# A change to a kernel

A Trainium2 kernel in Tile for eight cores. Each change is traced through the code before it is run; then its result is given, and at the end why.

## The inputs

From the reference program:

~~~python
D_MODEL = 1024
BATCH = 1
SEQ = 256
DEPTH = 2
D_FF = 2816
CHUNK = 128
A_GROUPS = 4
A_GROUP_CH = 128
A_HALF = A_GROUPS * A_GROUP_CH
N_HEADS = 8
HEAD_DIM = 64
ATT_W = N_HEADS * HEAD_DIM
IDX_HEADS = 8
IDX_DIM = 64
TOPK_MAX = 256
Q_BLOCK = 128
ROPE_THETA = 10000.0
EPS = 1e-6
SPLIT_SIZES = (A_HALF, A_HALF, ATT_W, ATT_W, ATT_W, IDX_HEADS * IDX_DIM, IDX_DIM, IDX_HEADS, D_MODEL, D_MODEL)
SPLIT_POINTS = tuple(int(v) for v in np.cumsum(SPLIT_SIZES)[:-1])
N_IN = int(sum(SPLIT_SIZES))
kernel_name = "hybrid_gmlp_dsa_macaron"
_drawn_inputs = setup_float32
def setup_float32(seed: int = 0) -> dict:
    key = jax.random.key(0)
    ks = jax.random.split(key, 20)
    f32 = jnp.float32
    def nrm(k, shape, scale):
        return jax.random.normal(k, shape, f32) * scale
    def gain(k, shape):
        return 1.0 + 0.05 * jax.random.normal(k, shape, f32)
    return {
        "x": jax.random.normal(ks[0], (BATCH, SEQ, D_MODEL), f32),
        "ffn1_norm": gain(ks[1], (DEPTH, D_MODEL)),
        "ffn1_w_gu": nrm(ks[2], (DEPTH, D_MODEL, 2 * D_FF), D_MODEL ** -0.5),
        "ffn1_w_down": nrm(ks[3], (DEPTH, D_FF, D_MODEL), D_FF ** -0.5),
        "mix_norm": gain(ks[4], (DEPTH, D_MODEL)),
        "w_in": nrm(ks[5], (DEPTH, D_MODEL, N_IN), D_MODEL ** -0.5),
        "b_gate": nrm(ks[6], (DEPTH, 2 * D_MODEL), 0.02),
        "gmlp_ln_g": gain(ks[7], (DEPTH, A_HALF)),
        "gmlp_ln_b": nrm(ks[8], (DEPTH, A_HALF), 0.02),
        "gmlp_w_s": nrm(ks[9], (DEPTH, A_GROUPS, CHUNK, CHUNK), 0.5 * CHUNK ** -0.5),
        "gmlp_b_s": 1.0 + 0.1 * jax.random.normal(ks[10], (DEPTH, A_GROUPS, CHUNK), f32),
        "w_pa": nrm(ks[11], (DEPTH, A_HALF, D_MODEL), A_HALF ** -0.5),
        "w_pb": nrm(ks[12], (DEPTH, ATT_W, D_MODEL), ATT_W ** -0.5),
        "w_out": nrm(ks[13], (DEPTH, D_MODEL, D_MODEL), D_MODEL ** -0.5),
        "ffn2_norm": gain(ks[14], (DEPTH, D_MODEL)),
        "ffn2_w_gu": nrm(ks[15], (DEPTH, D_MODEL, 2 * D_FF), D_MODEL ** -0.5),
        "ffn2_w_down": nrm(ks[16], (DEPTH, D_FF, D_MODEL), D_FF ** -0.5),
        "final_norm": gain(ks[17], (D_MODEL,)),
    }
def setup_float32(seed=0):
    import zlib
    import numpy as np
    out = dict(_drawn_inputs(seed))
    spreads = {}
    factors = {'b_gate': 8.0, 'gmlp_ln_g': 5.261, 'gmlp_ln_b': 8.0}
    for name, (base, spread) in spreads.items():
        noise = np.random.default_rng([zlib.crc32(name.encode()), seed]).standard_normal(out[name].shape)
        drawn = base * np.exp(spread * noise) if base else spread * noise
        out[name] = __import__('jax').numpy.asarray(drawn.astype(out[name].dtype))
    for name, factor in factors.items():
        out[name] = (out[name] * factor).astype(out[name].dtype)
    return out
def setup_inputs():
    return {k: jnp.asarray(v).astype(jnp.bfloat16) for k, v in setup_float32(0).items()}
~~~

## The kernel

This version passes the check below.

~~~python
from contextlib import ExitStack
import numpy as np
import ml_dtypes
from concourse import bass, mybir
BF = mybir.dt.bfloat16
F32 = mybir.dt.float32
AF = mybir.ActivationFunctionType
OP = mybir.AluOpType
AX = mybir.AxisListType
ALL = [list(range(8))]
C8 = ("core_a", "core_b", "hbm")
C4 = ("core_a", "core_b")
D, T, L, FF = 1024, 256, 2, 2816
FS = FF // 8
NEG = -1.0e30
SENT = -3.0e38
EPS = 1e-6
ATT = 64 ** -0.5
MT = [(0, 128), (128, 128), (256, 96)]
GC = 0.7978845608028654
GK = 0.044715
def input_shard_spec():
    return {
        "mix_norm": (None, C8),
        "ffn2_norm": (None, C8),
        "final_norm": (C8,),
        "ffn1_w_down": (None, C8, None),
        "ffn2_w_down": (None, C8, None),
        "gmlp_ln_g": (None, C8),
        "gmlp_ln_b": (None, C8),
        "gmlp_w_s": (None, C4, None, None),
        "gmlp_b_s": (None, C4, None),
        "w_pa": (None, None, C8),
        "w_pb": (None, None, C8),
        "w_out": (None, None, C8),
    }
def _tables():
    bf = ml_dtypes.bfloat16
    p = np.arange(128)
    t = np.arange(T, dtype=np.float64)
    inv = 10000.0 ** (-(2.0 * (p % 32)) / 64.0)
    ang = inv[:, None] * t[None, :]
    cos = np.cos(ang)
    sin = np.sin(ang) * np.where((p % 64) < 32, -1.0, 1.0)[:, None]
    ident = np.eye(128)
    sel = np.zeros((128, 2, 8))
    for g in range(2):
        sel[p, g, g * 4 + p // 32] = 1.0
    cf = np.concatenate([cos, sin], axis=1).astype(np.float32)
    perm = np.zeros((128, 128))
    swap = (p // 64) * 64 + ((p % 64) + 32) % 64
    perm[swap, p] = 1.0
    delta = (p[:, None] % 32 == np.arange(32)[None, :]).astype(np.float64)
    tril = np.tril(np.ones((128, 128)))
    rep = np.zeros((128, 128))
    rep[p % 32, p] = 1.0
    ones = np.tile(np.array([[1.0 / D, 4.0 / D]]), (128, 1))
    cb = np.concatenate([ident, perm, delta, ones, tril, -rep, sel.reshape(128, 16)], axis=1).astype(bf)
    s = np.arange(T)
    cz = np.zeros((8, 32, T), bf)
    for r in range(8):
        tok = np.concatenate([c * 128 + r * 16 + np.arange(16) for c in range(2)])
        cz[r] = np.where(s[None, :] <= tok[:, None], 0.0, NEG).astype(bf)
    return cf, cb, cz
def kernel(tc, ins, outs):
    nc = tc.nc
    PE, DVE, ACT, POOL, SP = nc.tensor, nc.vector, nc.scalar, nc.gpsimd, nc.sync
    cf_np, cb_np, cz_np = _tables()
    cf_d = nc.inline_tensor(cf_np, name="cf_tab")
    cb_d = nc.inline_tensor(cb_np, name="cb_tab")
    cz_d = nc.inline_tensor(cz_np, name="cz_tab")
    out = outs[0]
    pid_sp = SP.partition_id()
    pid_p = POOL.partition_id()
    pid_v = DVE.partition_id()
    ET = mybir.EngineType
    with ExitStack() as es:
        P = es.enter_context(tc.sbuf_pool(name="persist", bufs=1))
        WP = es.enter_context(tc.sbuf_pool(name="wts", bufs=2))
        W2 = es.enter_context(tc.sbuf_pool(name="work", bufs=2))
        PS = es.enter_context(tc.psum_pool(name="ps", bufs=2))
        es.enter_context(tc.manual_schedule(engines={ET.PE, ET.DVE, ET.Activation, ET.Pool, ET.SP}))
        def dep(inst, on):
            tc.add_manual_dep(inst.ins, on.ins.name, mybir.DependencyInfo(
                mybir.DependencyClass.Sync, mybir.DependencyReason.DATA), reason="pace")
        queue = []
        key = [None]
        def enq(cost, o, i, **kw):
            queue.append((cost, o, i, kw, key[0]))
        def need(*k):
            while any(q[4] == k for q in queue):
                pump(.01)
        def pump(budget, after=None):
            while queue and budget > 0:
                c, o, i, kw, _ = queue.pop(0)
                q = SP.dma_start(o, i, **kw)
                if after is not None:
                    dep(q, after)
                budget -= c
        wgu, wd, mw = {}, {}, [{} for _ in range(L)]
        def plan_gu(f, l, parts=(0, 1), step=2):
            if (f, l) not in wgu:
                wgu[f, l] = WP.tile([128, 8, 2, FS], BF, name="wgu")
            t = wgu[f, l]
            key[0] = ("gu", f, l)
            src = ins[f"ffn{f}_w_gu"][l].rearrange("(k p) (g c) -> p k g c", p=128, g=2)
            for q in parts:
                for kh in range(0, 8, step):
                    enq(.275 * step, t[:, kh:kh + step, q, :], src[:, kh:kh + step, q, bass.ds(pid_sp * FS, FS)])
        def plan_d(f, l, parts=(0, 1, 2)):
            if (f, l) not in wd:
                wd[f, l] = WP.tile([128, 3, D], BF, name="wd")
            t = wd[f, l]
            key[0] = ("d", f, l)
            src = ins[f"ffn{f}_w_down"][l]
            for j in parts:
                o, m = MT[j]
                enq(0.75, t[0:m, j, :], src[o:o + m, :])
        def w1(l, nm, shape, dt=BF):
            t = WP.tile(shape, dt, name=nm, bufs=1)
            mw[l][nm] = t
            key[0] = (nm, l)
            return t
        def plan_qk1(l):
            wi = ins["w_in"][l].rearrange("(k p) n -> p k n", p=128)
            t = w1(l, "qk1", [128, 8, 128])
            enq(.75, t[:, :, 0:64], wi[:, :, bass.ds(pid_sp * 64 + 2560, 64)])
            enq(.75, t[:, :, 64:128], wi[:, :, 3072:3136])
        def plan_wi(l):
            wi = ins["w_in"][l].rearrange("(k p) n -> p k n", p=128)
            t = w1(l, "wi", [128, 8, 8])
            enq(.45, t[:], wi[:, :, 3136:3144])
        def plan_qk2(l):
            wi = ins["w_in"][l].rearrange("(k p) n -> p k n", p=128)
            t = w1(l, "qk2", [128, 8, 128])
            enq(.75, t[:, :, 0:64], wi[:, :, bass.ds(pid_sp * 64 + 1024, 64)])
            enq(.75, t[:, :, 64:128], wi[:, :, bass.ds(pid_sp * 64 + 1536, 64)])
        def plan_vvu(l):
            wi = ins["w_in"][l].rearrange("(k p) n -> p k n", p=128)
            t = w1(l, "vvu", [128, 8, 192])
            enq(.75, t[:, :, 0:64], wi[:, :, bass.ds(pid_sp * 64 + 512, 64)])
            enq(.75, t[:, :, 64:128], wi[:, :, bass.ds(pid_sp * 64, 64)])
            enq(.75, t[:, :, 128:192], wi[:, :, bass.ds(pid_sp * 64 + 2048, 64)])
        def plan_g(l):
            wi = ins["w_in"][l].rearrange("(k p) n -> p k n", p=128)
            t = w1(l, "g", [128, 8, 2, 128])
            for j in range(2):
                for k in range(0, 8, 4):
                    enq(.75, t[:, k:k + 4, j, :], wi[:, k:k + 4, bass.ds(pid_sp * 128 + 3144 + j * 1024, 128)])
        def plan_small(l, pid=None):
            pid = pid_sp if pid is None else pid
            t = w1(l, "ws", [128, 128])
            enq(.2, t[:], ins["gmlp_w_s"][l, 0])
            t = w1(l, "bs", [128, 1])
            enq(.06, t[:], ins["gmlp_b_s"][l].rearrange("o p -> p o"), allow_slow_non_contiguous=True)
            t = w1(l, "lng", [128, 2, 64])
            enq(.1, t[:, 0, :], ins["gmlp_ln_g"][l:l + 1, :].broadcast_to([128, 64]))
            enq(.1, t[:, 1, :], ins["gmlp_ln_b"][l:l + 1, :].broadcast_to([128, 64]))
            t = w1(l, "bg", [128, 2])
            enq(.06, t[:], ins["b_gate"][l].rearrange("(j c) -> c j", j=2)[bass.ds(pid * 128, 128), :], allow_slow_non_contiguous=True)
        def plan_mix3(l):
            pa = w1(l, "pa", [64, 8, 128])
            enq(.75, pa[:], ins["w_pa"][l].rearrange("(r p) n -> p r n", p=64))
            pb = w1(l, "pb", [64, 8, 128])
            enq(.75, pb[:], ins["w_pb"][l].rearrange("(r p) n -> p r n", p=64))
            wo = w1(l, "wo", [128, 8, 128])
            wos = ins["w_out"][l].rearrange("(r p) n -> p r n", p=128)
            for k in range(0, 8, 4):
                enq(.75, wo[:, k:k + 4], wos[:, k:k + 4])
        xin = P.tile([128, 2, D], BF, name="xin")
        cb = P.tile([128, cb_np.shape[1]], BF, name="cb")
        identb, permb = cb[:, 0:128], cb[:, 128:256]
        delta32, onesb, trilb, nrepb = cb[:, 256:288], cb[:, 288:290], cb[:, 290:418], cb[:, 418:546]
        sel = cb[:, 546:562].rearrange("p (g h) -> p g h", g=2)
        g0 = P.tile([8, 128], BF, name="g0")
        SP.dma_start(xin[:, 0, :], ins["x"][0, 0:128, :])
        SP.dma_start(cb[:, 0:128], cb_d[:, 0:128])
        SP.dma_start(g0[:], ins["ffn1_norm"][0].rearrange("(k p) -> k p", p=128))
        SP.dma_start(xin[:, 1, :], ins["x"][0, 128:256, :])
        SP.dma_start(cb[:, 128:562], cb_d[:, 128:562])
        plan_d(1, 0, (0,))
        pump(99)
        plan_gu(1, 0)
        pump(99)
        plan_d(1, 0, (1, 2))
        pump(99)
        xown = P.tile([128, 2, 128], BF, name="xown")
        SP.dma_start(xown[:], ins["x"][0].rearrange("(c p) f -> p c f", p=128)[:, :, bass.ds(pid_sp * 128, 128)])
        gains = P.tile([128, 7], BF, name="gains")
        cf = P.tile([128, cf_np.shape[1]], F32, name="cf")
        cosT, sinT = cf[:, 0:256], cf[:, 256:512]
        identf = P.tile([128, 128], F32, name="identf")
        czb = P.tile([32, T], BF, name="czb")
        plan_qk1(0)
        plan_wi(0)
        key[0] = None
        enq(.8, cf[:], cf_d[:, :])
        enq(.1, czb[:], cz_d[bass.ds(pid_sp, 1), :, :].rearrange("o p s -> (o p) s"))
        plan_qk2(0)
        pump(99)
        plan_vvu(0)
        warm_t = P.tile([128, 512], BF, name="warm")
        POOL.memset(warm_t[:], 0.0)
        warm_p = PS.tile([128, 512], F32, name="w", bufs=1)
        mhalf = P.tile([128, 2], F32, name="mhalf")
        qscale = P.tile([128, 1], F32, name="qscale")
        DVE.memset(qscale[0:64], -ATT)
        DVE.memset(qscale[64:128], 1.0)
        early_t = P.tile([1, 16], BF, name="early")
        DVE.tensor_copy(early_t[:], warm_t[0:1, bass.ds(pid_v * 16, 16)])
        DVE.memset(mhalf[:], -0.5)
        hids = [P.tile([128, 384], BF, name=f"hid{h}") for h in range(2)]
        for t in hids:
            POOL.memset(t[:, FS:384], 0.0)
        gainf = P.tile([128, 7], F32, name="gainf")
        gainh = P.tile([128, 7], F32, name="gainh")
        xT = P.tile([128, 2, 128], F32, name="xT")
        xTg = P.tile([128, 2, 128], F32, name="xTg")
        xgt = [P.tile([128, 8, 128], BF, name=f"xg{i}") for i in range(4)]
        NX = 6 * L
        ssg = [P.tile([128, 8, 1], F32, name=f"ssg{i}") for i in range(NX)]
        rst = [P.tile([128, 8, 128], BF, name=f"rs{i}") for i in range(4)]
        qx = P.tile([128, 8, 2, 16], BF, name="qx")
        qxa = P.tile([128, 8, 2, 16], BF, name="qxa")
        kag = P.tile([128, 8, T], BF, name="kag")
        vag = P.tile([128, 8, 128], BF, name="vag")
        lst = P.tile([128, 8, 4], F32, name="lst")
        uag = P.tile([64, 8, T], BF, name="uag")
        oag = [P.tile([64, 8, 4, 32], BF, name=f"oag{g}") for g in range(2)]
        zag = [P.tile([128, 8, 128], BF, name=f"zag{h}") for h in range(2)]
        shared = xgt + ssg + rst + [qx, qxa, kag, vag, lst, uag] + oag + zag
        nex = 2 * NX + 4 * L + L * 10
        cc = es.enter_context(tc.collective(
            replica_groups=ALL, sems=nex, shared_outs=[t[:] for t in shared]))
        sems = list(cc.sems)
        def bcast(dst, src, dst_tile, repeat=None, rearrange=None, sizes=None):
            s = sems.pop(0)
            inc = cc.remote_dma_broadcast_einops(dst, src, remote_sem=s, repeat=repeat, rearrange=rearrange, sizes=sizes)
            cc.wait_inc(s, inc, acquire=[dst_tile[:]])
        act = ACT.activation
        cnt = [0]
        def warm(n, cols=512, after=None):
            for _ in range(n):
                i = PE.matmul(warm_p[:, 0:cols], warm_t[:, 0:128], warm_t[:, 0:cols], start=True, stop=True)
                if after is not None:
                    dep(i, after)
        def publish(h, ps, half, gi, final=False):
            o = Src()
            o.n = cnt[0]
            cnt[0] += 1
            o.x = xgt[o.n % 4]
            gs = gainh if half else gainf
            coef = 0.5 if half else 1.0
            o.x4 = 0 if gi in (2, 3, 6) else 1
            xb = W2.tile([128, 128], BF, name="xb", bufs=3)
            o.xb = DVE.scalar_tensor_tensor(xb[:], ps[:], gs[:, gi:gi + 1], xTg[:, h, :], OP.mult, OP.add)
            if final:
                pt = PS.tile([128, 128], BF, name="c")
                PE.transpose(pt[:], xb[:], identb)
            else:
                bcast(o.x[:], xb[:], o.x, repeat="R p f -> S p R f")
            DVE.scalar_tensor_tensor(xT[:, h, :], ps[:], coef, xT[:, h, :], OP.mult, OP.add)
            o.sq = W2.tile([128, 128], BF, name="sq")
            act(o.sq[:], xT[:, h, :], AF.Square)
            if final:
                xb = W2.tile([128, 128], BF, name="xbT", bufs=2)
                DVE.tensor_copy(xb[:], pt[:])
                bcast(o.x[:], xb[:], o.x, repeat="R p f -> S p R f")
            return o
        def publish2(o):
            p1 = PS.tile([128, 1], F32, name="c")
            PE.matmul(p1[:], o.sq[:], onesb[:, o.x4:o.x4 + 1], start=True, stop=True)
            ss = W2.tile([128, 1], F32, name="ss", bufs=3)
            DVE.tensor_scalar(ss[:], p1[:], (4.0 if o.x4 else 1.0) * EPS / 8, None, OP.add)
            n = o.n
            bcast(ssg[n][:], ss[:], ssg[n], repeat="R p f -> S p R f")
            def ssq():
                v = W2.tile([128, 1], F32, name="v", bufs=3)
                DVE.tensor_reduce(v[:], ssg[n][:, :, 0], AX.X, OP.add)
                return v
            o.ssq = ssq
        def regain(gnext):
            act(xTg[:], xT[:], AF.Copy, scale=gainf[:, gnext:gnext + 1])
        class Src:
            pass
        def rstd(o):
            v = o.ssq()
            r = W2.tile([128, 1], F32, name="r", bufs=4)
            POOL.tensor_tensor(r[:], v[:], mhalf[:, 0:1], OP.pow)
            return r
        def rbc(r, dst):
            ps = PS.tile([128, 128], F32, name="c")
            PE.matmul(ps[:], r[:].broadcast_to([128, 128]), identf, start=True, stop=True)
            act(dst, ps[:], AF.Copy)
        def ffn(f, l, S, gi, ri, final=False, pump0=0, pump1=(0, 0, 0), first=None, post=lambda: None, post2=None):
            wg, w_d = wgu[f, l], wd[f, l]
            need("gu", f, l)
            st8 = [Src(), Src()]
            def dgr(h):
                o = st8[h]
                o.dg = W2.tile([128, 128], BF, name="dgr")
                DVE.tensor_scalar(o.dg[:], identb, o.r[:], o.r[:], OP.mult, OP.mult)
            def gmm(h):
                o = st8[h]
                o.pg = PS.tile([128, FS], F32, name="a")
                for k in range(8):
                    i = PE.matmul(o.pg[:], S[h].x[:, k, :], wg[:, k, 0, :], start=k == 0, stop=k == 7)
                    if k == 0:
                        first = i
                return first
            def umm(h, tag="b"):
                o = st8[h]
                o.pu = PS.tile([128, FS], F32, name=tag, bufs=1 if tag == "b" else 2)
                for k in range(8):
                    i = PE.matmul(o.pu[:], S[h].x[:, k, :], wg[:, k, 1, :], start=k == 0, stop=k == 7)
                return i
            def gate(h):
                o = st8[h]
                th = W2.tile([128, FS], BF, name="th")
                act(th[:], o.pg[:], AF.Tanh, scale=o.r[:])
                o.a = W2.tile([128, FS], F32, name="a")
                DVE.scalar_tensor_tensor(o.a[:], th[:], 1.0, o.pg[:], OP.add, OP.mult)
            def hid(h):
                o = st8[h]
                DVE.tensor_tensor(hids[h][:, 0:FS], o.pu[:], o.a[:], OP.mult)
            def tr(h, eng):
                o = st8[h]
                pt = PS.tile([128, 3, 128], F32, name="c")
                for j in range(3):
                    PE.matmul(pt[:, j, :], hids[h][:, j * 128:j * 128 + 128], o.dg[:], start=True, stop=True)
                o.hT = W2.tile([128, 3, 128], BF, name="hT")
                if eng is ACT:
                    act(o.hT[:], pt[:], AF.Copy)
                else:
                    DVE.tensor_copy(o.hT[:], pt[:])
            def down(h, q):
                o = st8[h]
                if q == 0:
                    o.st = W2.tile([128, 8, 128], BF, name="st")
                for fts, tag in (((0, 1, 2, 3), "d"),) if q == 0 else (((4, 5), "d"), ((6, 7), "c")):
                    pd = PS.tile([128, len(fts), 128], F32, name=tag)
                    for fi, ft in enumerate(fts):
                        for j, (c0, m) in enumerate(MT):
                            i = PE.matmul(pd[:, fi, :], w_d[0:m, j, ft * 128:ft * 128 + 128], o.hT[0:m, j, :], start=j == 0, stop=j == 2)
                    if tag == "c" or q == 0:
                        act(o.st[:, fts[0]:fts[-1] + 1, :], pd[:], AF.Copy)
                    else:
                        DVE.tensor_copy(o.st[:, fts[0]:fts[-1] + 1, :], pd[:])
                if q == 1:
                    rr = rst[(ri * 2 + h) % 4]
                    bcast(rr[:], o.st[:], rr, rearrange="R p S f -> S p R f")
                return i
            def summ(h):
                rr = rst[(ri * 2 + h) % 4]
                ps = PS.tile([128, 128], F32, name="c")
                for k in range(8):
                    i = PE.matmul(ps[:], identb, rr[:, k, :], start=k == 0, stop=k == 7)
                o = publish(h, ps, False, gi, final)
                o.last = i
                return o
            st8[0].r = rstd(S[0])
            i = gmm(0)
            if not first:
                publish2(S[1])
            pump(pump0, i)
            if first:
                st8[1].r = rstd(S[1])
                gmm(1)
                pool_loads()
                gate(0)
                dgr(0)
                umm(0)
                hid(0)
                gate(1)
                dgr(1)
                umm(1, "d")
                tr(0, ACT)
                first()
            else:
                umm(0)
                gate(0)
                dgr(0)
                st8[1].r = rstd(S[1])
                regain(gi)
                gmm(1)
                hid(0)
                tr(0, ACT)
                gate(1)
                umm(1)
                dgr(1)
            need("d", f, l)
            down(0, 0)
            hid(1)
            tr(1, DVE)
            down(0, 1)
            i = down(1, 0)
            pump(pump1[0], i)
            i = down(1, 1)
            pump(pump1[1], i)
            post()
            if not post2:
                warm(2)
            o0 = summ(0)
            if final:
                publish2(o0)
            pump(pump1[2], o0.last)
            warm(1)
            o1 = summ(1)
            if not final:
                publish2(o0)
            if post2:
                post2()
            return [o0, o1]
        def swap_w(l):
            m = mw[l]
            m["qk1s"] = WP.tile([128, 8, 128], BF, name="qk1s", bufs=1)
            sw = m["qk1s"][:].rearrange("p k (b h c) -> p (k b) h c", b=2, h=2)
            so = m["qk1"][:].rearrange("p k (b h c) -> p (k b) h c", b=2, h=2)
            for q in range(2):
                DVE.tensor_copy(sw[:, :, q, :], so[:, :, 1 - q, :])
        def setup(l):
            m = mw[l]
            for nm in ("ws", "bs", "lng", "bg"):
                need(nm, l)
            wm = W2.tile([128, 128], BF, name="wm")
            rs = W2.tile([128, 1], F32, name="rs")
            DVE.scalar_tensor_tensor(wm[:], m["ws"][:], 1.0, trilb, OP.mult, OP.mult, accum_out=rs[:])
            pw = PS.tile([128, 128], BF, name="c")
            PE.transpose(pw[:], wm[:], identb)
            m["wsT"] = WP.tile([128, 128], BF, name="wsT", bufs=1)
            act(m["wsT"][:], pw[:], AF.Copy)
            m["bgf"] = WP.tile([128, 2], F32, name="bgf", bufs=1)
            DVE.tensor_scalar(m["bgf"][:], m["bg"][:], 0.5, None, OP.mult)
            DVE.tensor_scalar(rs[:], rs[:], 0.5, None, OP.mult)
            bsf = W2.tile([128, 1], F32, name="bsf")
            DVE.tensor_scalar(bsf[:], m["bs"][:], 0.5, None, OP.mult)
            m["gf"] = WP.tile([128, 64], F32, name="gf", bufs=1)
            DVE.tensor_scalar(m["gf"][:], m["lng"][:, 0, :], 0.5, None, OP.mult)
            m["bt"] = WP.tile([128, 64], F32, name="bt", bufs=1)
            DVE.tensor_scalar(m["bt"][:], m["lng"][:, 1, :], rs[:], bsf[:], OP.mult, OP.add)
        def mixer(l, S, gi, pumps):
            m = mw[l]
            R1 = W2.tile([128, 2, 128], BF, name="R1", bufs=1)
            QK = W2.tile([128, 2, 128], BF, name="QK", bufs=1)
            rb = W2.tile([128, 2, 128], F32, name="rb", bufs=1)
            hown = W2.tile([128, 8, 4, 2, 16], BF, name="hown", bufs=1)
            vt = W2.tile([128, 2, 64], BF, name="vt", bufs=1)
            ls = W2.tile([128, 2, 2], F32, name="ls", bufs=1)
            gx, gx2, yy = (W2.tile([128, 2, 128], F32, name=n_, bufs=1) for n_ in ("gx", "gx2", "yy"))
            G1, B1 = (W2.tile([128, 2, 64], F32, name=n_, bufs=1) for n_ in ("G1", "B1"))
            r = [None] * 2
            def mm8(w, h, tag="a"):
                pa = PS.tile([128, 128], F32, name=tag, bufs=1 if tag == "b" else 2)
                ii = []
                for k in range(8):
                    ii.append(PE.matmul(pa[:], w[:, k, :], S[h].x[:, k, :], start=k == 0, stop=k == 7))
                return pa, ii
            def cs(tab, h):
                return tab[:, h * 128:h * 128 + 128]
            def rope_mul(pa, tab, h, nm, scale=None):
                t = W2.tile([128, 128], F32, name=nm)
                if scale is not None:
                    DVE.scalar_tensor_tensor(t[:], pa[:], scale[:], cs(tab, h), OP.mult, OP.mult)
                else:
                    DVE.tensor_tensor(t[:], pa[:], cs(tab, h), OP.mult)
                return t
            def perm(xs):
                pb = PS.tile([128, 128], F32, name="b", bufs=1)
                PE.matmul(pb[:], permb, xs[:], start=True, stop=True)
                return pb
            def own(h):
                DVE.tensor_copy(hown[:, :, :, h, :], S[h].x[:, :, bass.ds(pid_v * 16, 16)].unsqueeze(2).broadcast_to([128, 8, 4, 16]))
            need("qk1", l)
            need("wi", l)
            need("qk2", l)
            pa0, ii = mm8(m["qk1"], 0)
            pump(pumps[0], ii[0])
            publish2(S[1])
            pb0, _ = mm8(m["qk1s"], 0, "b")
            t1 = rope_mul(pa0, cosT, 0, "t1")
            t2 = rope_mul(pb0, sinT, 0, "t2")
            r[0] = rstd(S[0])
            DVE.tensor_tensor(R1[:, 0, :], t1[:], t2[:], OP.add)
            own(0)
            pa1, _ = mm8(m["qk1"], 1)
            pb1, _ = mm8(m["qk1s"], 1, "b")
            t1 = rope_mul(pa1, cosT, 1, "t1")
            own(1)
            r[1] = rstd(S[1])
            t2 = rope_mul(pb1, sinT, 1, "t2")
            i = DVE.tensor_tensor(R1[:, 1, :], t1[:], t2[:], OP.add)
            bcast(qx[64:128], R1[0:64].rearrange("p c (s q) -> p c s q", s=8), qx, rearrange="R p c S q -> S p R c q")
            pump(pumps[1], i)
            need("vvu", l)
            rbc(r[0], rb[:, 0, :])
            pwi = PS.tile([128, 8], F32, name="c")
            for k in range(8):
                PE.matmul(pwi[:], hown[:, k].rearrange("p g c q -> p (g c q)"), m["wi"][:, k, :], start=k == 0, stop=k == 7)
            Wg = W2.tile([128, 2, 32], BF, name="Wg", bufs=1)
            wcol = W2.tile([128, 2], F32, name="wcol", bufs=1)
            for g in range(2):
                jk = W2.tile([128, 8], F32, name="jk")
                DVE.scalar_tensor_tensor(jk[:], pwi[:], 1.0, sel[:, g, :], OP.mult, OP.mult, accum_out=wcol[:, g:g + 1])
            for g in range(2):
                DVE.tensor_scalar(Wg[:, g, :], delta32, wcol[:, g:g + 1], None, OP.mult)
            xs, ta, tb = [], [], []
            pq = []
            for h in range(2):
                pa, _ = mm8(m["qk2"], h, "d")
                x_ = W2.tile([128, 128], BF, name="xs")
                act(x_[:], pa[:], AF.Copy, scale=qscale[:])
                xs.append(x_)
                pq.append(pa)
            rbc(r[1], rb[:, 1, :])
            pbA = perm(xs[0])
            for h in range(2):
                ta.append(rope_mul(pq[h], cosT, h, "ta", qscale))
            tb.append(rope_mul(pbA, sinT, 0, "tb"))
            kif = R1[64:128].rearrange("p c t -> p (c t)")
            qf = qx[64:128].rearrange("p r c q -> p (r c q)")
            rl = W2.tile([128, 2, T], BF, name="rl", bufs=1)
            psc = []
            for g in range(2):
                p_ = PS.tile([128, T], F32, name="a")
                PE.matmul(p_[:], qf[:, g * 128:g * 128 + 128], kif, start=True, stop=True)
                psc.append(p_)
            pbB = perm(xs[1])
            act(rl[:, 0, :], psc[0][:], AF.Relu)
            DVE.tensor_scalar(rl[:, 1, :], psc[1][:], 0.0, None, OP.max)
            pss = PS.tile([32, T], F32, name="c")
            PE.matmul(pss[:], identb[0:32, 0:32], czb[:], start=True, stop=False)
            for g in range(2):
                PE.matmul(pss[:], Wg[:, g, :], rl[:, g, :], start=False, stop=g == 1)
            tb.append(rope_mul(pbB, sinT, 1, "tb"))
            work = W2.tile([32, T], F32, name="wk", bufs=1)
            DVE.tensor_tensor(work[:], pss[:], rb[0:32].rearrange("p c t -> p (c t)"), OP.mult)
            for h in range(2):
                pv = PS.tile([128, 192], F32, name="d")
                for k in range(8):
                    PE.matmul(pv[:], S[h].x[:, k, :], m["vvu"][:, k, :], start=k == 0, stop=k == 7)
                act(gx[:, h, :], pv[:, 0:128], AF.Copy, scale=r[h][:])
                act(gx2[:, h, :], pv[:, 0:128], AF.Square, scale=r[h][:])
                act(vt[:, h, :], pv[:, 128:192], AF.Copy, scale=r[h][:])
            for h in range(2):
                POOL.tensor_tensor(ta[h][:], ta[h][:], tb[h][:], OP.add)
                POOL.tensor_tensor(QK[:, h, :], ta[h][:], rb[:, h, :], OP.mult)
            bcast(qxa[64:128], QK[0:64].rearrange("p c (s q) -> p c s q", s=8), qxa, rearrange="R p c S q -> S p R c q")
            bcast(kag[64:128], QK[64:128].rearrange("p c t -> p (c t)"), kag, repeat="R p f -> S p R f")
            bcast(vag[:], vt[:].rearrange("p c d -> p (c d)"), vag, repeat="R p f -> S p R f")
            tg = []
            def gates(j):
                need("g", l)
                p_ = PS.tile([128, 2, 128], F32, name="a")
                for h in range(2):
                    for k in range(8):
                        PE.matmul(p_[:, h, :], m["g"][:, k, j, :], S[h].x[:, k, :], start=k == 0, stop=k == 7)
                gs = W2.tile([128, 2, 128], F32, name="gs")
                act(gs[:], p_[:], AF.Copy)
                th = W2.tile([128, 2, 128], F32, name=f"tg{j}", bufs=1)
                tg.append((gs, th))
            def gate_mul(j):
                POOL.tensor_tensor(tg[j][0][:], tg[j][0][:], rb[:], OP.mult)
            def gate_tanh(j):
                act(tg[j][1][:], tg[j][0][:], AF.Tanh, scale=0.5, bias=m["bgf"][:, j:j + 1])
            def gelu1():
                DVE.scalar_tensor_tensor(gx2[:], gx2[:], 1.0 / GK, gx[:], OP.add, OP.mult)
                act(gx2[:], gx2[:], AF.Tanh, scale=GC * GK)
            def gelu2():
                jk = W2.tile([128, 64], F32, name="jk2")
                for h in range(2):
                    DVE.scalar_tensor_tensor(yy[:, h, 0:64], gx2[:, h, 0:64], 1.0, gx[:, h, 0:64], OP.add, OP.mult, accum_out=ls[:, h, 0:1])
                    act(jk[:], yy[:, h, 0:64], AF.Square, scale=512 ** -0.5, accum_out=ls[:, h, 1:2])
            def stat_send():
                bcast(lst[:], ls[:].rearrange("p h c -> p (h c)"), lst, repeat="R p f -> S p R f")
            def gelu3():
                DVE.scalar_tensor_tensor(yy[:, :, 64:128], gx2[:, :, 64:128], 1.0, gx[:, :, 64:128], OP.add, OP.mult)
            def ub_pre():
                POOL.tensor_tensor(G1[:], yy[:, :, 64:128], m["gf"][:].unsqueeze(1).broadcast_to([128, 2, 64]), OP.mult)
                POOL.tensor_tensor(B1[:], yy[:, :, 64:128], m["bt"][:].unsqueeze(1).broadcast_to([128, 2, 64]), OP.mult)
            st4 = W2.tile([128, 4], F32, name="st4")
            st42 = st4[:].rearrange("p (h c) -> p h c", h=2)
            m2 = W2.tile([128, 2], F32, name="m2")
            nmu = W2.tile([128, 2], F32, name="nmu")
            lr = W2.tile([128, 2], F32, name="lr")
            nb = W2.tile([128, 2], F32, name="nb")
            uT = W2.tile([64, 2, 128], BF, name="uT", bufs=1)
            vf = W2.tile([128, 2, 64], BF, name="vf", bufs=1)
            def ln1():
                DVE.tensor_reduce(st4[:], lst[:].rearrange("p r c -> p c r"), AX.X, OP.add)
            def ln2():
                DVE.scalar_tensor_tensor(m2[:], st42[:, :, 0], -1.0 / 512 ** 2, st42[:, :, 0], OP.mult, OP.mult)
            def ln3():
                DVE.tensor_tensor(m2[:], st42[:, :, 1], m2[:], OP.add)
                DVE.tensor_scalar(nmu[:], st42[:, :, 0], -1.0 / 512, None, OP.mult)
            def ln4():
                DVE.tensor_scalar(m2[:], m2[:], 0.0, 4 * EPS, OP.max, OP.add)
                POOL.tensor_tensor(lr[:], m2[:], mhalf[:], OP.pow)
                POOL.tensor_tensor(nb[:], nmu[:], lr[:], OP.mult)
                for h in range(2):
                    act(vf[:, h, :], yy[:, h, 0:64], AF.Identity, scale=lr[:, h:h + 1], bias=nb[:, h:h + 1])
            def uag_send():
                bcast(uag[:], uT[:].rearrange("p h t -> p (h t)"), uag, repeat="R p f -> S p R f")
            def causal():
                for g in range(2):
                    PE.matmul(psA[g][:], nrepb[0:32], czb[:], start=False, stop=False, skip_group_check=True)
            psA = [None, None]
            def heads(g):
                psA[g] = PS.tile([128, T], F32, name="d")
                for j in range(4):
                    h8 = g * 4 + j
                    PE.matmul(psA[g][j * 32:j * 32 + 32, :], qxa[64:128, h8].rearrange("p c q -> p (c q)"), kag[64:128, h8, :],
                              start=True, stop=False, skip_group_check=True)
            gates(0)
            fill = {
                4: [gelu1, lambda: gate_mul(0)],
                6: [gelu2, stat_send, lambda: gates(1)],
                7: [gelu3, ub_pre, lambda: gate_mul(1), lambda: gate_tanh(0)],
                8: [lambda: heads(0), lambda: heads(1), causal, lambda: gate_tanh(1), lambda: regain(gi)],
                10: [ln1],
                11: [ln2],
                12: [ln3],
                13: [ln4],
            }
            step = 0
            warm(2)
            for it in range(8):
                m8 = W2.tile([32, 8], F32, name="m8")
                i = DVE.max(m8[:], work[:])
                pump(pumps[2][it], i)
                for f_ in fill.get(step, ()):
                    f_()
                step += 1
                i = DVE.match_replace(work[:], m8[:], work[:], SENT)
                if 3 <= it <= 6:
                    warm(2, after=i)
                for f_ in fill.get(step, ()):
                    f_()
                step += 1
            mkb = W2.tile([32, T], BF, name="mkb", bufs=1)
            pump(1.6, i)
            i = DVE.tensor_scalar(mkb[:], work[:], -2.0e38, NEG, OP.is_gt, OP.mult)
            for g in range(2):
                PE.matmul(psA[g][:], nrepb[0:32], mkb[:], start=False, stop=True, skip_group_check=True)
            prs = []
            ubs = []
            for h in range(2):
                pm = PS.tile([128, 64], F32, name="a")
                PE.matmul(pm[:], m["wsT"][:], vf[:, h, :], start=True, stop=True)
                ubs.append(pm)
            warm(3)
            for g in range(2):
                mn = W2.tile([128, 1], F32, name="mn")
                DVE.tensor_reduce(mn[:], psA[g][:], AX.X, OP.min)
                pr = W2.tile([128, T], BF, name="pr")
                sme = W2.tile([128, 1], F32, name="sme")
                act(pr[:], psA[g][:], AF.Exp, scale=-1.0, bias=mn[:], accum_out=sme[:])
                prs.append((pr, sme))
            for g in range(2):
                uf = W2.tile([128, 64], F32, name="uf")
                DVE.tensor_tensor(uf[:], ubs[g][:], G1[:, g, :], OP.mult)
                ubs[g] = uf
            def norm(g):
                rc = W2.tile([128, 1], F32, name="rc")
                DVE.reciprocal(rc[:], prs[g][1][:])
                dg = W2.tile([128, 128], BF, name="dg")
                yield
                DVE.tensor_scalar(dg[:], identb, rc[:], None, OP.mult)
                pt = PS.tile([128, 2, 128], F32, name="a")
                for j in range(2):
                    PE.matmul(pt[:, j, :], prs[g][0][:, j * 128:j * 128 + 128], dg[:], start=True, stop=True)
                pT = W2.tile([128, 2, 128], BF, name="pT")
                pTs.append(pT)
                if g == 0:
                    act(pT[:], pt[:], AF.Copy)
                    yield
                else:
                    yield
                    DVE.tensor_copy(pT[:], pt[:])
                yield
            def ubt(g):
                ub = W2.tile([128, 64], BF, name="ub")
                DVE.tensor_tensor(ub[:], ubs[g][:], B1[:, g, :], OP.add)
                return ub
            pTs = []
            n0, n1 = norm(0), norm(1)
            next(n0)
            ub0 = ubt(0)
            next(n0)
            warm(1)
            next(n1)
            ub1 = ubt(1)
            next(n1)
            next(n1)
            for g, ub in enumerate((ub0, ub1)):
                pu = PS.tile([64, 128], BF, name="c")
                PE.transpose(pu[:], ub[:], identb)
                act(uT[:, g, :], pu[:], AF.Copy)
            uag_send()
            for g in range(2):
                po = PS.tile([64, 4, 32], F32, name="d")
                for j in range(4):
                    for kb in range(2):
                        PE.matmul(po[:, j, :], vag[:, g * 4 + j, kb * 64:kb * 64 + 64], pTs[g][:, kb, j * 32:j * 32 + 32], start=kb == 0, stop=kb == 1)
                ob = W2.tile([64, 4, 32], BF, name="ob")
                if g == 0:
                    act(ob[:], po[:], AF.Copy)
                else:
                    i = DVE.tensor_copy(ob[:], po[:])
                bcast(oag[g][:].rearrange("p r h q -> p r (h q)"), ob[:].rearrange("p h q -> p (h q)"), oag[g], repeat="R p f -> S p R f")
            pump(pumps[3], i)
            warm(6)
            for nm in ("pa", "pb", "wo"):
                need(nm, l)
            zas = []
            for h in range(2):
                py = PS.tile([128, 128], F32, name="c")
                for k in range(8):
                    PE.matmul(py[:], m["pa"][:, k, :], uag[:, k, h * 128:h * 128 + 128], start=k == 0, stop=k == 7)
                za = W2.tile([128, 128], F32, name="za")
                DVE.scalar_tensor_tensor(za[:], tg[0][1][:, h, :], 1.0, py[:], OP.add, OP.mult)
                zas.append(za)
            for h in range(2):
                py = PS.tile([128, 8, 16], F32, name="a")
                for k in range(8):
                    PE.matmul(py[:], m["pb"][:, k, :], oag[k // 4][:, :, k % 4, h * 16:h * 16 + 16], start=k == 0, stop=k == 7)
                zb = W2.tile([128, 128], F32, name="zb")
                DVE.scalar_tensor_tensor(zb[:], tg[1][1][:, h, :], 1.0, py[:].rearrange("p r q -> p (r q)"), OP.add, OP.mult)
                z = W2.tile([128, 128], BF, name="z")
                DVE.tensor_tensor(z[:], zb[:], zas[h][:], OP.add)
                bcast(zag[h][:], z[:], zag[h], repeat="R p f -> S p R f")
            warm(5)
            res = []
            for h in range(2):
                po = PS.tile([128, 128], F32, name="a")
                for k in range(8):
                    PE.matmul(po[:], m["wo"][:, k, :], zag[h][:, k, :], start=k == 0, stop=k == 7)
                res.append(publish(h, po, True, gi))
            publish2(res[0])
            warm(2)
            return res
        warm(6)
        pgm = PS.tile([128, 8], BF, name="c")
        PE.transpose(pgm[:], g0[:], identb[0:8, 0:8])
        g0f = P.tile([128, 8], F32, name="g0f")
        DVE.tensor_copy(g0f[:], pgm[:])
        S0 = []
        for h in range(2):
            o = Src()
            xt = xgt[2 + h]
            o.x = xt
            ss0 = P.tile([128, 1], F32, name=f"ss0_{h}")
            S0.append((o, xt, ss0))
        def load_x(h):
            o, xt, ss0 = S0[h]
            for q in range(2):
                pt = PS.tile([128, 4, 128], BF, name="d")
                for j in range(4):
                    k = q * 4 + j
                    PE.transpose(pt[:, j, :], xin[:, h, k * 128:k * 128 + 128], identb)
                DVE.tensor_tensor(xt[:, q * 4:q * 4 + 4, :], pt[:], g0f[:, q * 4:q * 4 + 4].unsqueeze(2).broadcast_to([128, 4, 128]), OP.mult)
            jk = W2.tile([128, D], BF, name="jkx", bufs=1)
            act(jk[:], xin[:, h, :], AF.Square, scale=2.0 * D ** -0.5, accum_out=ss0[:])
            DVE.tensor_scalar(ss0[:], ss0[:], 4 * EPS, None, OP.add)
            o.ssq = lambda: ss0
        load_x(0)
        POOL.tensor_copy(identf[:], identb)
        load_x(1)
        def pool_loads():
            for j, nm in ((2, "mix_norm"), (4, "ffn2_norm")):
                POOL.dma_start(gains[:, j:j + 2], ins[nm].rearrange("l p -> p l"), allow_slow_non_contiguous=True)
            POOL.dma_start(gains[:, 1:2], ins["ffn1_norm"][1:2, bass.ds(pid_p * 128, 128)].rearrange("l p -> p l"), allow_slow_non_contiguous=True)
            POOL.dma_start(gains[:, 6:7], ins["final_norm"].rearrange("(p o) -> p o", o=1), allow_slow_non_contiguous=True)
            keep = list(queue)
            queue.clear()
            plan_small(0, pid_p)
            while queue:
                c, o, i, kw, _ = queue.pop(0)
                POOL.dma_start(o, i, **kw)
            queue.extend(keep)
        def own_x():
            for h in range(2):
                pt = PS.tile([128, 128], BF, name="c")
                PE.transpose(pt[:], xown[:, h, :], identb)
                act(xT[:, h, :], pt[:], AF.Copy)
        def own_gain():
            DVE.tensor_copy(gainf[:, 1:7], gains[:, 1:7])
            DVE.tensor_scalar(gainh[:, 1:7], gainf[:, 1:7], 0.5, None, OP.mult)
            regain(2)
        S = [s[0] for s in S0]
        plan_g(0)
        for l in range(L):
            last = l == L - 1
            g2 = 6 if last else 1
            S = ffn(1, l, S, 2 + l, 2 * l, pump0=(0, 5.4)[l], pump1=((0, 0, .7), (0, 0, 0))[l], post=lambda: (own_gain() if l == 0 else None, swap_w(l)), post2=lambda: setup(l),
                    first=own_x if l == 0 else None)
            if l == 0:
                plan_mix3(l)
            plan_gu(2, l)
            plan_d(2, l)
            if l == 0:
                plan_gu(1, l + 1)
            S = mixer(l, S, 4 + l, ((1.4, 2.9, (.5, 0, .5, 0, .5, 1, .5, 1), 1.0), (.7, 1.5, (.5, 0, .5, 0, .5, .5, .5, .5), 1.0))[l])
            if not last:
                plan_d(1, l + 1)
                plan_qk1(l + 1)
                plan_wi(l + 1)
                plan_small(l + 1)
                plan_qk2(l + 1)
                plan_vvu(l + 1)
                plan_g(l + 1)
                plan_mix3(l + 1)
            S = ffn(2, l, S, g2, 2 * l + 1, final=last, pump0=6, pump1=(.7, 0, .7) if l == 0 else (0, 0, 0))
        publish2(S[1])
        for h in range(2):
            rr = rstd(S[h])
            ot = W2.tile([128, D], BF, name="ot", bufs=2)
            DVE.tensor_scalar(ot[:], S[h].x[:].rearrange("p r f -> p (r f)"), rr[:], None, OP.mult)
            SP.dma_start(out[0, h * 128:h * 128 + 128, :], ot[:])
~~~

## The check

Each version is built for the chip and then run in the instruction-level simulator with its race detector on. The run must end, and the outputs must be finite and agree with the reference within bounds. A version can fail by a data race, a semaphore race, a deadlock, NaN or inf, wrong values, a read of memory that it has not written, or a refusal by the build. The simulator fills memory that was never written with NaN and refuses most reads of bytes that still belong to an earlier tile. Tile gives a tile its slot at its first write; tiles of one tag take their slots in the order in which the code first writes them, while other ready work may be reordered; a deadlock over slots is found when the kernel is built.

## Change 1, to the kernel above

~~~diff
--- before.py
+++ after.py
@@ -244,7 +244,7 @@
                 i = PE.matmul(warm_p[:, 0:cols], warm_t[:, 0:128], warm_t[:, 0:cols], start=True, stop=True)
                 if after is not None:
                     dep(i, after)
-        def publish(h, ps, half, gi, final=False):
+        def publish(h, ps, half, gi, final=False, hook=lambda: None):
             o = Src()
             o.n = cnt[0]
             cnt[0] += 1
@@ -257,6 +257,7 @@
             if final:
                 pt = PS.tile([128, 128], BF, name="c")
                 PE.transpose(pt[:], xb[:], identb)
+                hook()
             else:
                 bcast(o.x[:], xb[:], o.x, repeat="R p f -> S p R f")
             DVE.scalar_tensor_tensor(xT[:, h, :], ps[:], coef, xT[:, h, :], OP.mult, OP.add)
@@ -308,10 +309,12 @@
                     if k == 0:
                         first = i
                 return first
-            def umm(h, tag="b"):
+            def umm(h, tag="b", mid=None):
                 o = st8[h]
                 o.pu = PS.tile([128, FS], F32, name=tag, bufs=1 if tag == "b" else 2)
                 for k in range(8):
+                    if mid and k == 4:
+                        mid()
                     i = PE.matmul(o.pu[:], S[h].x[:, k, :], wg[:, k, 1, :], start=k == 0, stop=k == 7)
                 return i
             def gate(h):
@@ -350,12 +353,12 @@
                     rr = rst[(ri * 2 + h) % 4]
                     bcast(rr[:], o.st[:], rr, rearrange="R p S f -> S p R f")
                 return i
-            def summ(h):
+            def summ(h, hook=lambda: None):
                 rr = rst[(ri * 2 + h) % 4]
                 ps = PS.tile([128, 128], F32, name="c")
                 for k in range(8):
                     i = PE.matmul(ps[:], identb, rr[:, k, :], start=k == 0, stop=k == 7)
-                o = publish(h, ps, False, gi, final)
+                o = publish(h, ps, False, gi, final, hook)
                 o.last = i
                 return o
             st8[0].r = rstd(S[0])
@@ -373,9 +376,7 @@
                 hid(0)
                 gate(1)
                 dgr(1)
-                umm(1, "d")
-                tr(0, ACT)
-                first()
+                umm(1, "d", lambda: tr(0, ACT))
             else:
                 umm(0)
                 gate(0)
@@ -390,6 +391,8 @@
                 dgr(1)
             need("d", f, l)
             down(0, 0)
+            if first:
+                first()
             hid(1)
             tr(1, DVE)
             down(0, 1)
@@ -401,15 +404,15 @@
             if not post2:
                 warm(2)
             o0 = summ(0)
-            if final:
-                publish2(o0)
             pump(pump1[2], o0.last)
-            warm(1)
-            o1 = summ(1)
+            if not final:
+                warm(3)
+            o1 = summ(1, (lambda: publish2(o0)) if final else (lambda: None))
             if not final:
                 publish2(o0)
             if post2:
                 post2()
+                warm(2)
             return [o0, o1]
         def swap_w(l):
             m = mw[l]
@@ -423,12 +426,9 @@
             for nm in ("ws", "bs", "lng", "bg"):
                 need(nm, l)
             wm = W2.tile([128, 128], BF, name="wm")
+            m["wm"] = wm
             rs = W2.tile([128, 1], F32, name="rs")
             DVE.scalar_tensor_tensor(wm[:], m["ws"][:], 1.0, trilb, OP.mult, OP.mult, accum_out=rs[:])
-            pw = PS.tile([128, 128], BF, name="c")
-            PE.transpose(pw[:], wm[:], identb)
-            m["wsT"] = WP.tile([128, 128], BF, name="wsT", bufs=1)
-            act(m["wsT"][:], pw[:], AF.Copy)
             m["bgf"] = WP.tile([128, 2], F32, name="bgf", bufs=1)
             DVE.tensor_scalar(m["bgf"][:], m["bg"][:], 0.5, None, OP.mult)
             DVE.tensor_scalar(rs[:], rs[:], 0.5, None, OP.mult)
@@ -438,6 +438,12 @@
             DVE.tensor_scalar(m["gf"][:], m["lng"][:, 0, :], 0.5, None, OP.mult)
             m["bt"] = WP.tile([128, 64], F32, name="bt", bufs=1)
             DVE.tensor_scalar(m["bt"][:], m["lng"][:, 1, :], rs[:], bsf[:], OP.mult, OP.add)
+        def setup2(l):
+            m = mw[l]
+            pw = PS.tile([128, 128], BF, name="c")
+            PE.transpose(pw[:], m["wm"][:], identb)
+            m["wsT"] = WP.tile([128, 128], BF, name="wsT", bufs=1)
+            act(m["wsT"][:], pw[:], AF.Copy)
         def mixer(l, S, gi, pumps):
             m = mw[l]
             R1 = W2.tile([128, 2, 128], BF, name="R1", bufs=1)
@@ -515,7 +521,6 @@
             pbA = perm(xs[0])
             for h in range(2):
                 ta.append(rope_mul(pq[h], cosT, h, "ta", qscale))
-            tb.append(rope_mul(pbA, sinT, 0, "tb"))
             kif = R1[64:128].rearrange("p c t -> p (c t)")
             qf = qx[64:128].rearrange("p r c q -> p (r c q)")
             rl = W2.tile([128, 2, T], BF, name="rl", bufs=1)
@@ -524,16 +529,17 @@
                 p_ = PS.tile([128, T], F32, name="a")
                 PE.matmul(p_[:], qf[:, g * 128:g * 128 + 128], kif, start=True, stop=True)
                 psc.append(p_)
-            pbB = perm(xs[1])
             act(rl[:, 0, :], psc[0][:], AF.Relu)
             DVE.tensor_scalar(rl[:, 1, :], psc[1][:], 0.0, None, OP.max)
             pss = PS.tile([32, T], F32, name="c")
             PE.matmul(pss[:], identb[0:32, 0:32], czb[:], start=True, stop=False)
             for g in range(2):
                 PE.matmul(pss[:], Wg[:, g, :], rl[:, g, :], start=False, stop=g == 1)
-            tb.append(rope_mul(pbB, sinT, 1, "tb"))
+            tb.append(rope_mul(pbA, sinT, 0, "tb"))
+            pbB = perm(xs[1])
             work = W2.tile([32, T], F32, name="wk", bufs=1)
             DVE.tensor_tensor(work[:], pss[:], rb[0:32].rearrange("p c t -> p (c t)"), OP.mult)
+            tb.append(rope_mul(pbB, sinT, 1, "tb"))
             for h in range(2):
                 pv = PS.tile([128, 192], F32, name="d")
                 for k in range(8):
@@ -611,6 +617,7 @@
                     PE.matmul(psA[g][j * 32:j * 32 + 32, :], qxa[64:128, h8].rearrange("p c q -> p (c q)"), kag[64:128, h8, :],
                               start=True, stop=False, skip_group_check=True)
             gates(0)
+            setup2(l)
             fill = {
                 4: [gelu1, lambda: gate_mul(0)],
                 6: [gelu2, stat_send, lambda: gates(1)],
@@ -791,7 +798,7 @@
         for l in range(L):
             last = l == L - 1
             g2 = 6 if last else 1
-            S = ffn(1, l, S, 2 + l, 2 * l, pump0=(0, 5.4)[l], pump1=((0, 0, .7), (0, 0, 0))[l], post=lambda: (own_gain() if l == 0 else None, swap_w(l)), post2=lambda: setup(l),
+            S = ffn(1, l, S, 2 + l, 2 * l, pump0=(0, 6.3)[l], pump1=((0, 0, .7), (0, 0, 0))[l], post=lambda: (own_gain() if l == 0 else None, swap_w(l)), post2=lambda: setup(l),
                     first=own_x if l == 0 else None)
             if l == 0:
                 plan_mix3(l)
@@ -799,7 +806,7 @@
             plan_d(2, l)
             if l == 0:
                 plan_gu(1, l + 1)
-            S = mixer(l, S, 4 + l, ((1.4, 2.9, (.5, 0, .5, 0, .5, 1, .5, 1), 1.0), (.7, 1.5, (.5, 0, .5, 0, .5, .5, .5, .5), 1.0))[l])
+            S = mixer(l, S, 4 + l, ((1.4, 2.9, (.5, 0, .5, 0, .5, 1, .5, 1), 1.0), (1.4, 1.5, (.5, 0, .5, 0, .5, .5, .5, .5), 1.0))[l])
             if not last:
                 plan_d(1, l + 1)
                 plan_qk1(l + 1)
@@ -809,10 +816,15 @@
                 plan_vvu(l + 1)
                 plan_g(l + 1)
                 plan_mix3(l + 1)
-            S = ffn(2, l, S, g2, 2 * l + 1, final=last, pump0=6, pump1=(.7, 0, .7) if l == 0 else (0, 0, 0))
+            S = ffn(2, l, S, g2, 2 * l + 1, final=last, pump0=6, pump1=(0, 0, .7) if l == 0 else (0, 0, 0))
         publish2(S[1])
-        for h in range(2):
-            rr = rstd(S[h])
-            ot = W2.tile([128, D], BF, name="ot", bufs=2)
-            DVE.tensor_scalar(ot[:], S[h].x[:].rearrange("p r f -> p (r f)"), rr[:], None, OP.mult)
-            SP.dma_start(out[0, h * 128:h * 128 + 128, :], ot[:])
+        r0 = rstd(S[0])
+        ot = [W2.tile([128, D], BF, name="ot", bufs=2) for _ in range(2)]
+        xo = [S[h].x[:].rearrange("p r f -> p (r f)") for h in range(2)]
+        DVE.tensor_scalar(ot[0][:], xo[0], r0[:], None, OP.mult)
+        SP.dma_start(out[0, 0:128, :], ot[0][:])
+        r1 = rstd(S[1])
+        DVE.tensor_scalar(ot[1][:, 0:640], xo[1][:, 0:640], r1[:], None, OP.mult)
+        act(ot[1][:, 640:], xo[1][:, 640:], AF.Copy, scale=r1[:])
+        SP.dma_start(out[0, 128:256, 0:640], ot[1][:, 0:640])
+        ACT.dma_start(out[0, 128:256, 640:], ot[1][:, 640:])
~~~

### Trace

1. The diff in order.
   - `publish` gains `hook`, called in the `final` branch after `PE.transpose(pt[:], xb[:], identb)`.
   - `umm` gains `mid`, called before k=4.
   - `summ` passes `hook` on.
   - In the `first` branch `tr(0, ACT)` moves inside `umm(1, "d", ...)`, and `first()` moves behind `down(0, 0)`.
   - In the final FFN, `publish2(o0)` moves from between the two `summ` calls into the hook of `summ(1)`. The warm counts change.
   - `setup` loses the `wsT` transpose; `setup2` gets it after `gates(0)`, reading `m["wm"]`.
   - In the mixer, `tb` for h=0 and `perm(xs[1])` move later (PSUM tag "b").
   - Pump budgets change.
   - The output tail is split over DVE, ACT, SP and the ACT queue.

2. PSUM budget. Tags of `PS`: "w" one buffer, "a" two, "b" one, "c" two, "d" two. That is 8 banks, and the Trainium skill's PSUM page gives 8 banks per partition. So tag "c" has exactly two slots and all banks are taken.

3. `umm` with `mid`. Does the interrupted group lose its sum? `o.pu` for h=1 sits in a "d" bank, while `tr(0)` writes `pt` under "c". The PSUM page confines what a starting matmul clears to its own bank, so k=4..7 continue to add. Operands: `hids[0]` is written by `hid(0)` and `o.dg` by `dgr(0)`, both earlier in the code. `hT` goes out through ACT behind `gate(1)`, which needs only `pg` and `r`. `down(0, 0)` reads `hT` afterwards. The lines `hid(0)`, `gate(1)`, `dgr(1)` ahead of `umm(1, ...)` close it.

4. `first()` after `down(0, 0)`. `own_x` takes two "c" tiles, each evacuated by an ACT copy. The earlier "c" user is `tr(0)`'s `pt`, released by the ACT copy into `hT`. `down(0, 0)` takes one "d" slot while `pu` of h=1 holds the other until `hid(1)`; one is enough for q=0, since its only group is `((0, 1, 2, 3), "d")`. `down(0, 1)` comes after `hid(1)`. The first reader of `xT` is `regain(2)` in `post()`, still later. No gap here.

5. The hook, by hand. Last layer, `ffn(2, 1, ..., final=True)`:
   - `summ(0)`: `ps0` ("c"), `publish` with the default hook, `pt0` ("c"). The DVE order is xb, xT (last read of `ps0`), copy of `pt0`. Both tiles end there.
   - `summ(1)`: `ps1` takes one "c" slot at its first matmul, after `ps0` is released. In `publish`, DVE reads `ps1` for `xb`. Then `PE.transpose(pt[:], ...)` puts `pt1` in the other slot, after `pt0` is released.
   - Now `hook()` runs `publish2(o0)`: `p1 = PS.tile([128, 1], F32, name="c")`, and `PE.matmul(p1[:], o.sq[:], ...)` is its first write. It needs a third "c" slot.

6. Could either slot be free at that point? `ps1` has one more reader, `DVE.scalar_tensor_tensor(xT[:, h, :], ps[:], coef, ...)`, which the code writes after `hook()`. `pt1` has its only reader, `DVE.tensor_copy(xb[:], pt[:])`, later still, after the Square. A tile is released only after all its accessors, so both slots are held, and `p1`'s matmul must wait for that xT instruction on DVE.

7. Can DVE reach the xT instruction? DVE's code order in this stretch is: `o.xb` for h=1; then, from the hook, `DVE.tensor_scalar(ss[:], p1[:], ...)`; then the xT update; then, after ACT's Square, the copy of `pt1`. `ss` reads `p1`, so it waits for the PE matmul. `tc.manual_schedule(engines={ET.PE, ET.DVE, ...})` names both PE and DVE, so the order of the code is the order of their streams. The Trainium skill's PSUM page also states that VectorE's queue is strict FIFO. The cycle:
   - the PE matmul of `p1` waits for the release of `ps1`;
   - the release of `ps1` waits for DVE's xT update;
   - that update stands behind `ss` on DVE;
   - `ss` waits for `p1`.

8. Could the older arrangement have had the same shape? There `publish2(o0)` stood between `summ(0)` and `summ(1)`: both readers of `ps0` and the reader of `pt0` were already ahead of `ss` on DVE, so `p1` got its slot. The other `publish2` calls also come after all readers of a `publish`. Only the new hook has two live "c" tiles whose readers lie behind the requester. Non-final calls do not run the hook, since it is inside `if final:`.

9. Could reordering rescue it? If DVE were free to run the xT update ahead of `ss`, `ps1` would be released and the cycle would vanish. The `manual_schedule` line covers DVE, so the printed code gives no such freedom. A fixed cycle over slots is met while the build allots them.

10. `setup2`. `wm` has two buffers and is allocated once per layer, so `m["wm"]` survives from `setup(l)`. `wsT` is written after `gates(0)` and first read by `pm` after the eight rounds. `pw` takes a "c" slot; `pss`, the last "c" user, was already read by the multiply into `work`. For l=1, layer 0's matmuls have read the single `wsT`. Closed by the position of `setup2(l)` before the `fill` loop.

11. Rope order. "b" has one buffer: `pbA` is read by `tb` for h=0, now just before `pbB = perm(xs[1])`, and `pbB` by `tb` for h=1 after `work`. Reader before the next writer each time. `pq` holds both "d" slots until `ta`, which precedes `pv`. Sound.

12. Pumps and tail. Budgets shift when queue entries are issued, not their order, and `need(...)` still drains by key before use, except for `qk1`: `swap_w(1)` reads it in `post()`, ahead of `need("qk1", l)`, and there `pump0` of 6.3 has already issued both `qk1` entries. In the tail, `ot[1]` columns 0 to 639 come from DVE and 640 to 1023 from ACT, disjoint, with matching DMAs; the ACT copy takes `scale=r1[:]`, a [128,1] operand. Nothing wrong there.

13. Weighing. The one fault is the slot cycle on "c" in the last `summ(1)`. It depends on no timing: three tiles are wanted from two slots, with the release behind the requester's own consumer on DVE. No earlier fault was traced. The forecast is a deadlock, expected to be reported as the kernel is built.

Verdict before the run: it deadlocks (chance of passing: 6 in 100).

### Result

The version deadlocked.

~~~text
concourse.bass_interp.DeadlockException: Deadlock detected!
Tile c_2084 (needed by I-2085, InstMatmult from kernel.py::273) is waiting for a slot of tag 'c' (without tag= or offset=, a tile's tag is its name) of pool 'ps' (bufs=2); all of that tag's slots are held by c_2071, c_2082.
If the tiles on a line above must be live at the same time, raise bufs= for their tag or give some of them another tag.
Core 0, ins I-2087, InstTensorScalarPtr from kernel.py::275 deadlocked waiting for instruction I-2085, InstMatmult from kernel.py::273 to complete in instruction I-2087
Core 0, ins I-2088, InstRemoteDMABroadcastHostgenTriggerAnt from kernel.py::238 deadlocked waiting for instruction I-2087, InstTensorScalarPtr from kernel.py::275 to complete in instruction I-2088
Core 0, ins I-2089, InstRemoteWaitInc from kernel.py::239 deadlocked waiting for instruction I-2088, InstRemoteDMABroadcastHostgenTriggerAnt from kernel.py::238 to complete in instruction I-2089
Core 0, ins I-2090, InstTensorScalarPtr from kernel.py::263 deadlocked waiting for instruction I-2087, InstTensorScalarPtr from kernel.py::275 to start in instruction I-2090
Core 0, ins I-2092, InstActivation from kernel.py::265 deadlocked waiting for instruction I-2090, InstTensorScalarPtr from kernel.py::263 to complete in instruction I-2092
Core 0, ins I-2094, InstTensorCopy from kernel.py::268 deadlocked waiting for instruction I-2090, InstTensorScalarPtr from kernel.py::263 to start in instruction I-2094
Core 0, ins I-2095, InstRemoteDMABroadcastHostgenTriggerAnt from kernel.py::238 deadlocked waiting for instruction I-2094, InstTensorCopy from kernel.py::268 to complete in instruction I-2095
Core 0, ins I-2095, InstRemoteDMABroadcastHostgenTriggerAnt from kernel.py::238 deadlocked waiting for instruction I-2089, InstRemoteWaitInc from kernel.py::239 to start in instruction I-2095
[cut]
~~~

## Trying a fix

Steps 5 to 7 found it: `p1` (`c_2084`, I-2085) needs a slot held by `ps` and `pt` (`c_2071`, `c_2082`), while the `xT` update I-2090 waits behind `ss`, I-2087. The message is cut. The repair must put the last `ps` reader before `hook()`.

~~~diff
--- before.py
+++ after.py
@@ -258,8 +258,8 @@
                 pt = PS.tile([128, 128], BF, name="c")
                 PE.transpose(pt[:], xb[:], identb)
-                hook()
             else:
                 bcast(o.x[:], xb[:], o.x, repeat="R p f -> S p R f")
             DVE.scalar_tensor_tensor(xT[:, h, :], ps[:], coef, xT[:, h, :], OP.mult, OP.add)
+            hook()
             o.sq = W2.tile([128, 128], BF, name="sq")
             act(o.sq[:], xT[:, h, :], AF.Square)
~~~

DVE now issues both `ps` reads before `ss`, so the first "c" slot frees while `pt` keeps the other, and `p1` fits. The two `sq` tiles have two buffers, and the sends keep their order, so no new cycle is traced. Only the final FFN passes a real hook. The remaining risk is a fault hidden behind the deadlock, in the split tail or the reordered mixer, whose operands and slots appear sound. Chance of passing: 92 in 100.

The patched version passed the check.

The pass confirms that moving `hook()` behind the `xT` update clears the slot cycle, and that nothing behind it fails this check; the patched version was not run on a chip. The patch cures the fault. It gives up the early place of `p1` and `ss`, which now follow the second half's `xT` update. Another repair, which was not tried, is to give `p1` the tag "a" in the hook, since "a" is idle there. So the last `ps` reader did not have to come before `hook()`, as the text before the run says it must. No other hunk was tested alone.

## Why change 1 failed

Deciding rule, from the code and the message: a PSUM slot stays held until all its tile's accessors have run, so a new tile of a full tag can be had only if, for one of the tiles that hold the slots, every remaining accessor can run without waiting for the new tile. Here each holder has a reader behind `ss`, the new tile's reader, in the fixed order of DVE. Before the change, the position of `publish2(o0)` ahead of `summ(1)` in the final FFN gave that order.

On a chip. The build stops while the instructions are being ordered, so no program exists and nothing reaches a chip.

The trace in hindsight. Steps 5 to 7 decided it and hold: two "c" tiles live, a third asked for, and the readers that would free a slot behind the requester's consumer on DVE. Step 8's contrast and step 9's reading of `manual_schedule` hold too.

The doubts closed in steps 3, 4 and 10 to 12 concern lines that the patched version keeps, so its pass settles them together for the check, though not one by one. No step rested on a left-out line.

To carry over. When a call that allocates a PSUM tile is moved into the middle of another routine under a manual schedule, count the tiles of its tag live there, and, if the slots are all held, check that the remaining accessors of at least one of those tiles wait for nothing that depends on the new tile, either by their place on the same engine or through a chain over other engines.
